# Order of the first loads on the sync queue in the gated-delta chunk phase, with a load helper that can issue a subset of its four transfers

A Trainium2 kernel in raw Bass, reviewed for correctness before it was run.

## The reference

~~~python
import jax, jax.numpy as jnp
from jax import lax
import numpy as np
D_MODEL = 1024
BATCH = 1
SEQ = 1024
DEPTH = 2
N_META = 16
CONV_WIDTH = 4
NORM_EPS = 1e-6
RG_WIDTH = 2 * D_MODEL
RG_BLOCK = 256
RG_BLOCKS = RG_WIDTH // RG_BLOCK
RG_C = 8.0
DN_HEAD_DIM = 128
DN_QK_HEADS = D_MODEL // DN_HEAD_DIM
DN_V_HEADS = 2 * DN_QK_HEADS
DN_QK_WIDTH = DN_QK_HEADS * DN_HEAD_DIM
DN_V_WIDTH = DN_V_HEADS * DN_HEAD_DIM
DN_CONV_CH = 2 * DN_QK_WIDTH + DN_V_WIDTH
DN_PROJ = DN_CONV_CH + DN_V_WIDTH + 4 * DN_V_HEADS
CHUNK = 64
N_A_LAYERS = (DEPTH + 1) // 2
N_B_LAYERS = DEPTH // 2
kernel_name = "hybrid_rglru_gdn_meta_encoder"
def rms_norm(x, w):
    xf = x.astype(jnp.float32)
    y = xf * lax.rsqrt(jnp.mean(xf * xf, axis=-1, keepdims=True) + NORM_EPS)
    return (y * w.astype(jnp.float32)).astype(x.dtype)
def l2_norm(x):
    return x * lax.rsqrt(jnp.sum(x * x, axis=-1, keepdims=True) + NORM_EPS)
def dwconv(x, w):
    k, c = w.shape
    return lax.conv_general_dilated(
        x, w.astype(x.dtype)[:, None, :], window_strides=(1,),
        padding=[((k - 1) // 2, k // 2)],
        dimension_numbers=("NWC", "WIO", "NWC"), feature_group_count=c)
def linear_recurrence(a, b):
    def combine(l, r):
        return l[0] * r[0], r[0] * l[1] + r[1]
    _, h = lax.associative_scan(combine, (a, b), axis=1)
    return h
def rglru_mixer(y, w_in, conv_w, conv_b, gate_w, gate_b, lam, w_out):
    bsz, t, _ = y.shape
    xb, zb = jnp.split(y @ w_in, 2, axis=-1)
    xb = dwconv(xb, conv_w) + conv_b.astype(y.dtype)
    xf = xb.astype(jnp.float32)
    xh = xb.reshape(bsz, t, RG_BLOCKS, RG_BLOCK)
    outs = []
    for d in range(2):
        gates = jnp.einsum("btnc,gncm->gbtnm", xh, gate_w[d].astype(y.dtype)) \
            + gate_b[d][:, None, None].astype(y.dtype)
        r = jax.nn.sigmoid(gates[0].astype(jnp.float32)).reshape(bsz, t, RG_WIDTH)
        i = jax.nn.sigmoid(gates[1].astype(jnp.float32)).reshape(bsz, t, RG_WIDTH)
        log_a = -RG_C * jax.nn.softplus(-lam[d].astype(jnp.float32)) * r
        a = jnp.exp(log_a)
        b = jnp.sqrt(-jnp.expm1(2.0 * log_a)) * (i * xf)
        if d == 1:
            h = jnp.flip(linear_recurrence(jnp.flip(a, 1), jnp.flip(b, 1)), 1)
        else:
            h = linear_recurrence(a, b)
        outs.append(h)
    o = (outs[0] + outs[1]) * jax.nn.silu(zb.astype(jnp.float32))
    return o.astype(y.dtype) @ w_out
def chunk_gated_delta(q, k, v, g, beta):
    c = q.shape[3]
    dv = v.shape[-1]
    incl = jnp.tril(jnp.ones((c, c), dtype=bool))
    strict = jnp.tril(jnp.ones((c, c), dtype=bool), -1)
    gc = jnp.cumsum(g, axis=-1)
    diff = gc[..., :, None] - gc[..., None, :]
    decay = jnp.exp(jnp.where(incl, diff, -jnp.inf))
    kb = k * beta[..., None]
    a_mat = jnp.where(strict, jnp.einsum("bhnid,bhnjd->bhnij", kb, k) * decay, 0.0)
    eye = jnp.eye(c, dtype=q.dtype)
    rhs = jnp.concatenate([v * beta[..., None], kb * jnp.exp(gc)[..., None]], axis=-1)
    sol = lax.linalg.triangular_solve(a_mat + eye, rhs, left_side=True, lower=True,
                                      unit_diagonal=True)
    u, w = sol[..., :dv], sol[..., dv:]
    qk = jnp.einsum("bhnid,bhnjd->bhnij", q, k) * decay
    q_dec = q * jnp.exp(gc)[..., None]
    k_tail = k * jnp.exp(gc[..., -1:] - gc)[..., None]
    g_tot = jnp.exp(gc[..., -1])
    def step(s, inp):
        u_n, w_n, qk_n, qd_n, kt_n, gt_n = inp
        v_new = u_n - jnp.einsum("bhck,bhkv->bhcv", w_n, s)
        o = jnp.einsum("bhck,bhkv->bhcv", qd_n, s) + jnp.einsum("bhcj,bhjv->bhcv", qk_n, v_new)
        s = s * gt_n[..., None, None] + jnp.einsum("bhck,bhcv->bhkv", kt_n, v_new)
        return s, o
    bsz, hh = q.shape[0], q.shape[1]
    s0 = jnp.zeros((bsz, hh, q.shape[-1], dv), q.dtype)
    xs = tuple(jnp.moveaxis(z, 2, 0) for z in (u, w, qk, q_dec, k_tail, g_tot))
    _, o = lax.scan(step, s0, xs)
    return jnp.moveaxis(o, 0, 2)
def delta_direction(q, k, v, g, beta, reverse):
    bsz, t, hh, _ = q.shape
    n_pad = (-t) % CHUNK
    arrs = [q, k, v, g, beta]
    if reverse:
        arrs = [jnp.flip(z, 1) for z in arrs]
    lo, hi = (0, n_pad) if reverse else (n_pad, 0)
    arrs = [jnp.pad(z, [(0, 0), (lo, hi)] + [(0, 0)] * (z.ndim - 2)) for z in arrs]
    tp = t + n_pad
    nc = tp // CHUNK
    qc, kc, vc = [z.reshape(bsz, nc, CHUNK, hh, -1).transpose(0, 3, 1, 2, 4) for z in arrs[:3]]
    gcn, bc = [z.reshape(bsz, nc, CHUNK, hh).transpose(0, 3, 1, 2) for z in arrs[3:]]
    o = chunk_gated_delta(qc, kc, vc, gcn, bc)
    o = o.transpose(0, 2, 3, 1, 4).reshape(bsz, tp, hh, -1)[:, lo:tp - hi]
    return jnp.flip(o, 1) if reverse else o
def deltanet_mixer(y, w_in, conv_w, a_log, dt_bias, norm_w, w_out):
    bsz, t, _ = y.shape
    proj = y @ w_in
    qkv, z, ab = jnp.split(proj, [DN_CONV_CH, DN_CONV_CH + DN_V_WIDTH], axis=-1)
    qkv = jax.nn.silu(dwconv(qkv, conv_w))
    q, k, v = jnp.split(qkv, [DN_QK_WIDTH, 2 * DN_QK_WIDTH], axis=-1)
    rep = DN_V_HEADS // DN_QK_HEADS
    q = l2_norm(q.reshape(bsz, t, DN_QK_HEADS, DN_HEAD_DIM).astype(jnp.float32)) * (DN_HEAD_DIM ** -0.5)
    k = l2_norm(k.reshape(bsz, t, DN_QK_HEADS, DN_HEAD_DIM).astype(jnp.float32))
    q = jnp.repeat(q, rep, axis=2)
    k = jnp.repeat(k, rep, axis=2)
    v = v.reshape(bsz, t, DN_V_HEADS, DN_HEAD_DIM).astype(jnp.float32)
    ab = ab.astype(jnp.float32)
    a_in = ab[..., :2 * DN_V_HEADS].reshape(bsz, t, 2, DN_V_HEADS)
    b_in = ab[..., 2 * DN_V_HEADS:].reshape(bsz, t, 2, DN_V_HEADS)
    g = -jnp.exp(a_log.astype(jnp.float32)) * jax.nn.softplus(a_in + dt_bias.astype(jnp.float32))
    beta = jax.nn.sigmoid(b_in)
    o_f = delta_direction(q, k, v, g[:, :, 0], beta[:, :, 0], reverse=False)
    o_b = delta_direction(q, k, v, g[:, :, 1], beta[:, :, 1], reverse=True)
    o = rms_norm(o_f + o_b, norm_w) * jax.nn.silu(z.reshape(bsz, t, DN_V_HEADS, DN_HEAD_DIM).astype(jnp.float32))
    return o.reshape(bsz, t, DN_V_WIDTH).astype(y.dtype) @ w_out
def setup_inputs(seed: int = 0) -> dict:
    key = jax.random.key(seed)
    ks = jax.random.split(key, 16)
    nrm = jax.random.normal
    f32 = jnp.float32
    a0 = jax.random.uniform(ks[8], (N_A_LAYERS, 2, RG_WIDTH), f32, 0.9, 0.999)
    dt = jax.random.uniform(ks[13], (N_B_LAYERS, 2, DN_V_HEADS), f32, 0.001, 0.1)
    return {
        "x": nrm(ks[0], (BATCH, SEQ, D_MODEL), f32),
        "meta_tokens": nrm(ks[1], (N_META, D_MODEL), f32),
        "norm_w": 1.0 + 0.1 * nrm(ks[2], (DEPTH, 2, D_MODEL), f32),
        "rg_w_in": nrm(ks[3], (N_A_LAYERS, D_MODEL, 2 * RG_WIDTH), f32) * D_MODEL ** -0.5,
        "rg_conv_w": nrm(ks[4], (N_A_LAYERS, CONV_WIDTH, RG_WIDTH), f32) * CONV_WIDTH ** -0.5,
        "rg_conv_b": 0.01 * nrm(ks[5], (N_A_LAYERS, RG_WIDTH), f32),
        "rg_gate_w": nrm(ks[6], (N_A_LAYERS, 2, 2, RG_BLOCKS, RG_BLOCK, RG_BLOCK), f32) * RG_BLOCK ** -0.5,
        "rg_gate_b": 0.1 * nrm(ks[7], (N_A_LAYERS, 2, 2, RG_BLOCKS, RG_BLOCK), f32),
        "rg_lambda": jnp.log(a0) - jnp.log1p(-a0),
        "rg_w_out": nrm(ks[9], (N_A_LAYERS, RG_WIDTH, D_MODEL), f32) * RG_WIDTH ** -0.5,
        "dn_w_in": nrm(ks[10], (N_B_LAYERS, D_MODEL, DN_PROJ), f32) * D_MODEL ** -0.5,
        "dn_conv_w": nrm(ks[11], (N_B_LAYERS, CONV_WIDTH, DN_CONV_CH), f32) * CONV_WIDTH ** -0.5,
        "dn_a_log": jnp.log(jax.random.uniform(ks[12], (N_B_LAYERS, 2, DN_V_HEADS), f32, 1.0, 16.0)),
        "dn_dt_bias": jnp.log(jnp.expm1(dt)),
        "dn_norm_w": 1.0 + 0.1 * nrm(ks[14], (N_B_LAYERS, DN_HEAD_DIM), f32),
        "dn_w_out": nrm(ks[15], (N_B_LAYERS, DN_V_WIDTH, D_MODEL), f32) * DN_V_WIDTH ** -0.5,
    }
def reference(x, meta_tokens, norm_w, rg_w_in, rg_conv_w, rg_conv_b, rg_gate_w, rg_gate_b,
              rg_lambda, rg_w_out, dn_w_in, dn_conv_w, dn_a_log, dn_dt_bias, dn_norm_w, dn_w_out):
    bsz = x.shape[0]
    meta = jnp.broadcast_to(meta_tokens.astype(x.dtype)[None], (bsz, N_META, x.shape[-1]))
    h = jnp.concatenate([meta, x], axis=1)
    for i in range(DEPTH):
        y = rms_norm(h, norm_w[i, 0])
        j = i // 2
        if i % 2 == 0:
            y = rglru_mixer(y, rg_w_in[j], rg_conv_w[j], rg_conv_b[j], rg_gate_w[j],
                            rg_gate_b[j], rg_lambda[j], rg_w_out[j])
        else:
            y = deltanet_mixer(y, dn_w_in[j], dn_conv_w[j], dn_a_log[j], dn_dt_bias[j],
                               dn_norm_w[j], dn_w_out[j])
        h = h + rms_norm(y, norm_w[i, 1])
    return h[:, N_META:]
_drawn_inputs = setup_inputs
def setup_inputs(seed=0):
    import zlib
    import numpy as np
    out = dict(_drawn_inputs(seed))
    spreads = {}
    factors = {}
    for name, (base, spread) in spreads.items():
        noise = np.random.default_rng([zlib.crc32(name.encode()), seed]).standard_normal(out[name].shape)
        drawn = base * np.exp(spread * noise) if base else spread * noise
        out[name] = __import__('jax').numpy.asarray(drawn.astype(out[name].dtype))
    for name, factor in factors.items():
        out[name] = (out[name] * factor).astype(out[name].dtype)
    return out
~~~

## The kernel before

This version passed the check below.

Parts that the change does not touch are left out, as marked.

~~~python
import math
from contextlib import ExitStack
import numpy as np
import concourse.bass as bass
from concourse import mybir
F32 = mybir.dt.float32
F32R = mybir.dt.float32r
ALU = mybir.AluOpType
ACT = mybir.ActivationFunctionType
P = 128
D = 1024
KT = D // P
SEQ, META = 1024, 16
T = SEQ + META
CH = 104
NC = T // CH
PIECES = [(0, 416), (416, 416), (832, 208)]
EVEN = [(0, 348), (348, 346), (694, 346)]
AB_PIECES = [(6, (0, 512)), (7, (512, 512)), (3, (1024, 16))]
CPB = 4
W = 2048
WT = W // P
RG_BLOCKS = 8
QK_HEADS = 8
V_HEADS = 16
EPS = 1e-6
LEVELS = 7
UNIT = KT * P
FIRST_COLUMNS = (W // 2, 0, W, W + P)
A_CONV, A_GATEB = 0, 64
B_NORM, B_CONVB, B_LAM, B_DNNORM = 0, 32, 48, 80
class Phase(ExitStack):
# ... lines 33 to 36 left out
    def semaphore(self, name):
        self.sems.append(self.enter_context(self.nc.semaphore(name)))
        return self.sems[-1]
    @property
    def passed(self):
        if not self._passed:
            self._passed.append(self.semaphore("passed"))
        return self._passed[0]
    def counter(self, name, per=0, start=1, ahead=0, given=0):
        self.counters.append(Sem(self.semaphore(name), per, start, ahead, given))
        return self.counters[-1]
    def block(self):
        if self.counters:
            with self.nc.Block() as block:
                def begin(e, which):
                    for k in self.counters[which::5]:
                        e.sem_inc(k.sem, k.start + k.given)
# ... lines 54 to 78 left out
def build(nc, x, meta_tokens, norm_w, rg_w_in, rg_conv_w, rg_conv_b, rg_gate_w, rg_gate_b, rg_lambda,
          rg_w_out, dn_w_in, dn_conv_w, dn_a_log, dn_dt_bias, dn_norm_w, dn_w_out, out):
    with ExitStack() as top:
        def sb(stack, name, shape, dt=F32, **side):
            return stack.enter_context(nc.sbuf_tensor(name, shape, dt, **side))
# ... lines 84 to 87 left out
        h_dram = nc.dram_tensor("h_scratch", (KT, P, T), F32, kind="Internal").ap()
        o_dram = nc.dram_tensor("o_scratch", (WT, P, T), F32, kind="Internal").ap()
        rows_dram = nc.dram_tensor("rows_scratch", (2, 2 * V_HEADS, T), F32, kind="Internal").ap()
        nq_dram = nc.dram_tensor("nq_scratch", (QK_HEADS, NC, CH, 8 * CH), F32, kind="Internal").ap()
        qk_dram = nc.dram_tensor("qk_scratch", (2 * QK_HEADS, P, T), F32, kind="Internal").ap()
        z_dram = nc.dram_tensor("z_scratch", (V_HEADS, P, T), F32, kind="Internal").ap()
        krow_dram = nc.dram_tensor("krow_scratch", (QK_HEADS, CH, NC * P), F32, kind="Internal").ap()
        vrow_dram = nc.dram_tensor("vrow_scratch", (QK_HEADS, CH, NC * 2 * P), F32, kind="Internal").ap()
        ps = top.enter_context(nc.psum_tensor("ps", [P, 8, 512], F32))
# ... lines 97 to 157 left out
def setup(nc, sb, ps, c, x, meta_tokens, norm_w, rg_conv_w, rg_conv_b, rg_gate_b, rg_lambda,
          dn_conv_w, dn_norm_w, ht):
    with Phase(nc) as s:
        prow = sb(s, "prow", [P, 3, P])
        ROWS = 4
# ... lines 163 to 165 left out
        sem = lambda n: s.semaphore(n)
# ... lines 167 to 328 left out
def norms(nc, sb, ps, c, tag, h_dram, yt, ysum, post, pre, yhi, ylo, out=None, h=None, ab=None, first=None,
          lead=None):
    par = c["par"]
    with Phase(nc) as s:
        ht = sb(s, tag + "_h", [P, KT, T]) if h is None else h
        sq = sb(s, tag + "_sq", [P, 2, T])
        RN, TMP = (1, 3) if lead else (2, 4)
        rn = sb(s, tag + "_rn", [P, RN, T])
        tmp = sb(s, tag + "_tmp", [P, TMP, T]) if pre is not None else None
        ROWS = 4
        orow = sb(s, tag + "_orow", [CH, ROWS, D]) if out is not None else None
        groups = ((0, NC),) if out is None else ((0, NC // 2), (NC // 2, NC))
        sem = lambda n: s.semaphore(tag + n)
# ... lines 342 to 496 left out
class Weights:
    def __init__(self, nc, sb, s, tag, parts, act_units=0, ahead=0, room=None, come=0, given=None):
# ... lines 499 to 506 left out
        self.split = s.counter(tag + "_w_split", per, 2, ahead, given)
    def load(self, e, n, j, *pairs, gone=0):
        e.wait_ge(self.split.sem, self.split.at(n, j - 1 - gone))
        hold(e, self.passed)
# ... lines 511 to 553 left out
def rg_loop(nc, sb, ps, c, yhi, ylo, room, w_in, gate_w, o_dram, w_out, y, ysum, twin, o_raw):
    with Phase(nc) as s:
# ... lines 556 to 567 left out
        S = lambda name, per=0, start=1: s.counter("rg_" + name, per, start)
# ... lines 569 to 580 left out
        o_in = [s.semaphore(f"rgo_o_in{k}") for k in range(WT - 2)]
        hi_done, lo_dve, lo_pool = (s.semaphore("rgo_" + name) for name in ("ohi", "olo_dve", "olo_pool"))
# ... lines 583 to 587 left out
        LAST = RG_BLOCKS - 1
        OPU = 4
        BY_POOL = range(5, 11)
        BY_DVE = [0, 1, 2, 3, 4, 11, 12, 13, 14, 15]
        DT = [(d, t) for d in (1, 0) for t in range(2)]
        X0, X1, G0, G1, Z0, Z1 = range(6)
        @block.sync
        def _(e):
# ... lines 596 to 618 left out
            def out_columns(n, j):
                wo.load(e, n, j, (lambda r: r.rearrange("p (k m) -> p k m", k=OPU),
                                  out_cols[:, j, :, bass.ds(n * 2 * P, 2 * P)]))
            def load(*ks):
                for k in ks:
                    e.dma_start(o_src[k], o_dram[k]).then_inc(o_in[k], 16)
# ... lines 625 to 889 left out
        def _(e):
            def taps_in(n):
                e.wait_ge(taps.sem, taps.at(n, 0))
                taps_of = par[:, 0, A_CONV:A_CONV + 64].rearrange("p (j t) -> p j t", t=WT)
                e.tensor_copy(dpar[:, :, :], taps_of[:, 1:4, bass.ds(n * 2, 2)]).then_inc(dpar_done.sem, 1)
                e.wait_ge(dpar_done.sem, dpar_done.at(n, 1))
            def convolve(n, t, these=(1, 2, 3)):
# ... lines 897 to 967 left out
def dn_project(nc, sb, ps, c, t, yhi, ylo, room, w_in, row_consts, rows_dram, qk_dram, krow_dram, vrow_dram, z_dram,
               nq_dram):
    AB, HD = 4 * V_HEADS, 2 * V_HEADS
    with Phase(nc) as s:
# ... lines 972 to 977 left out
        RING = 5
# ... lines 979 to 998 left out
        sem = lambda n: s.semaphore("ab_" + n)
# ... lines 1000 to 1004 left out
        S = lambda name, per=0, start=1: s.counter("dp_" + name, per, start)
# ... lines 1006 to 1021 left out
        OFF = (*FIRST_COLUMNS, 2 * W, 2 * W + P)
        MUL = (P, P, 2 * P, 2 * P, 2 * P, 2 * P)
# ... lines 1024 to 1027 left out
        def _(e):
            cols = w_in[0].rearrange("(k p) m -> p k m", p=P)
            gc_rows = rows_dram[1].rearrange("(d h) t -> d h t", d=2)
            def load(n, j):
                wt.load(e, n, j, (lambda r: r.rearrange("p (k m) -> p k m", k=KT),
                                  cols[:, :, bass.ds(n * MUL[j] + OFF[j], P)]))
# ... lines 1034 to 1041 left out
            def store_qk(n, i):
                e.wait_ge(normed.sem, normed.at(n, i + 1))
                hold(e, s.passed)
                e.dma_start(qk_dram.rearrange("a p t -> p a t")[:, bass.ds(n * 2 + i, 1), :],
                            qk[:, i:i + 1, :]).then_inc(qk_out[i].sem, 16)
            def store_rows(n, dram, rows, groups, done):
                e.wait_ge(row_done.sem, row_done.at(n, groups))
                hold(e, s.passed)
                e.dma_start(dram.rearrange("n c x -> c n x")[:, bass.ds(n, 1), :], rows).then_inc(done.sem, 16)
            def store_z(n, i):
                e.wait_ge(z_out.sem, z_out.at(n, 2 * i + 2))
                hold(e, s.passed)
                e.dma_start(z_dram.rearrange("a p t -> p a t")[:, bass.ds(n * 2 + i, 1), :],
                            zs[:, i:i + 1, :]).then_inc(z_st[i].sem, 16)
            def store_nq(n, *chunks):
                for k in chunks:
# ... lines 1058 to 1068 left out
            def turn(n, last, first=False):
                ahead = (lambda j: None) if last else (lambda j: load(n + 1, j))
                if not first:
                    load_decays(n)
                load(n, 4), load(n, 5)
                if first:
                    store_tables()
# ... lines 1076 to 1079 left out
                store_qk(n, 1)
                store_rows(n, krow_dram, krow.rearrange("c k m -> c (k m)").unsqueeze(1), 3, krow_out)
                store_nq(n, 0, 1)
                ahead(2)
# ... lines 1084 to 1086 left out
                ahead(3)
                store_rows(n, vrow_dram, vrow.rearrange("c k r m -> c (k r m)").unsqueeze(1), 8, vrow_out)
                store_nq(n, 6, 7, 8, 9)
                store_z(n, 1)
# ... lines 1091 to 1100 left out
        def _(e):
# ... lines 1102 to 1105 left out
            def turn(n, last):
                def strengths(*chunks):
                    for k in chunks:
                        e.wait_ge(nb_done.sem, nb_done.at(n, k + 1))
                        for d in range(2):
                            v = nq[k % RING][:, d, 0]
                            ins = e.tensor_tensor(v, v, bcol[:, d, step_of(k, d), :].unsqueeze(2)
                                                  .to_broadcast([CH, 2, CH]), ALU.mult)
                        ins.then_inc(nt_done.sem, 1)
# ... lines 1115 to 1126 left out
        def _(e):
# ... lines 1128 to 1148 left out
            def keys_by_tokens(n, q):
# ... lines 1150 to 1154 left out
                for i in range(min(4, NC - 4 * q)):
                    ins = e.transpose(ps[0:CH, 6 + q % 2, i * P:(i + 1) * P], qk[:, 0, cs(4 * q + i)],
                                      c["ident"][:, :])
                ins.then_inc(turned.sem, 1)
# ... lines 1159 to 1168 left out
            def products(n, k):
# ... lines 1170 to 1172 left out
                else:
                    e.wait_ge(raw_done.sem, raw_done.at(n, k - 1))
                e.matmul(ps[0:CH, 7 - k % 2, 0:2 * CH], qk[:, 0, cs(k)], qk[:, :, cs(k)], start=True, stop=True) \
                    .then_inc(gram.sem, 1)
            def strengths_by_tokens():
# ... lines 1178 to 1266 left out
        def _(e):
            e.wait_ge(pad_done.sem, pad_done.at(0, 1))
            def turn(n, first=False):
# ... lines 1270 to 1288 left out
                def square(i):
                    e.wait_ge(silu.sem, silu.at(n, i + 1))
                    if i == 0:
                        e.wait_ge(gm_done.sem, gm_done.at(n, 0))
                        e.wait_ge(picked.sem, picked.at(n, 0))
                    e.activation(sq[:, i, :], qk[:, i, :], ACT.Square, scale=0.5).then_inc(sq_done.sem, 1)
                def logs(i):
                    e.wait_ge(normed.sem, normed.at(n, i - 1))
# ... lines 1297 to 1312 left out
                def z(i):
                    e.wait_ge(tile.sem, tile.at(n, i + 5))
                    e.wait_ge(z_st[i].sem, z_st[i].at(n, 0))
                    for src, dst in even_parts(ps, 3 * i, zs[:, i, :]):
                        e.activation(dst, src, ACT.Tanh, scale=0.5).then_inc(z_tanh.sem, 1)
                def keys_out(q):
# ... lines 1319 to 1321 left out
                    k0, k1 = 4 * q, min(4 * q + 4, NC)
                    e.activation(krow[:, k0:k1, :].rearrange("p a m -> p (a m)"),
                                 ps[0:CH, 6 + q % 2, 0:(k1 - k0) * P], ACT.Copy).then_inc(row_done.sem, 1)
                def values_out(q):
                    e.wait_ge(turned.sem, turned.at(n, q + 4))
                    if q == 0:
                        e.wait_ge(vrow_out.sem, vrow_out.at(n, 0))
                    e.activation(vrow[:, 2 * q:2 * q + 2, :, :].rearrange("p a b m -> p (a b m)"),
                                 ps[0:CH, q % 3, :], ACT.Copy, scale=0.25).then_inc(row_done.sem, 1)
                def products_out(*chunks):
# ... lines 1332 to 1406 left out
        def _(e):
            conv_w = par[:, 2, :].rearrange("p (j t) -> p j t", t=32)
            def columns(n):
                e.wait_ge(nt_done.sem, nt_done.at(n, 0))
                e.tensor_copy(gcol[:, :, :, :], t["gc"][:, :, :, bass.ds(n * 2, 2)]).then_inc(cols_done.sem, 1)
                e.tensor_copy(bcol[:, :, :, :], t["beta"][:, :, :, bass.ds(n * 2, 2)]).then_inc(cols_done.sem, 1)
            def swaps():
                first = c["level_mask"][:, 0, :, 0:CH]
# ... lines 1415 to 1422 left out
            def inputs():
                e.wait_ge(consts_in, 32)
                e.wait_ge(ab_t, 1)
                for k0, k1 in ((0, 8), (8, NC)):
                    src = ps[0:CH, 6 + k0 // 8, 0:(k1 - k0) * AB].rearrange("p (k m) -> p k m", m=AB)
                    e.tensor_tensor(xa[:, k0:k1, :], src[:, :, 0:HD],
                                    consts[:, 0, :].unsqueeze(1).to_broadcast([CH, k1 - k0, HD]), ALU.add) \
                        .then_inc(dve, 1)
            def strengths():
# ... lines 1432 to 1435 left out
                for dd in range(2):
                    ea = consts[:, 2, dd * V_HEADS:(dd + 1) * V_HEADS].unsqueeze(1).to_broadcast([CH, NC, V_HEADS])
                    e.scalar_tensor_tensor(g_tok[:, dd, :, :], turned_d(spv, dd), -1.0, ea, ALU.mult, ALU.mult) \
                        .then_inc(dve, 1)
# ... lines 1440 to 1455 left out
            def turn(n, first=False):
                e.tensor_copy(dpar[:, :, 0:1], conv_w[:, :, bass.ds(n + 8, 1)]).then_inc(dpar_done.sem, 1)
                e.tensor_copy(dpar[:, :, 1:2], conv_w[:, :, bass.ds(n, 1)]).then_inc(dpar_done.sem, 1)
                e.tensor_copy(dpar[:, :, 2:4], conv_w[:, :, bass.ds(n * 2 + 16, 2)]).then_inc(dpar_done.sem, 1)
                if not first:
                    columns(n)
# ... lines 1462 to 1470 left out
                def norm(i):
                    e.wait_ge(rn_done.sem, rn_done.at(n, i + 1))
                    e.tensor_tensor(qk[:, i, :], qk[:, i, :], rn[:, i, :], ALU.mult).then_inc(normed.sem, 1)
                def z(i):
                    e.wait_ge(z_tanh.sem, z_tanh.at(n, 2 * i + 2))
                    for src, dst in even_parts(ps, 3 * i, zs[:, i, :]):
                        e.scalar_tensor_tensor(dst, dst, 1.0, src, ALU.add, ALU.mult).then_inc(z_out.sem, 1)
                def differences(*chunks):
# ... lines 1479 to 1487 left out
                def systems(*chunks):
                    for k in chunks:
# ... lines 1490 to 1493 left out
                        if k >= 2:
                            e.wait_ge(qkt_done.sem, qkt_done.at(n, k - 1))
                        e.tensor_tensor(gm[:, b], raw[:, k].unsqueeze(1).to_broadcast([CH, 2, 2, CH]),
                                        c["gram_mask"][:, :, :, :], ALU.mult).then_inc(gm_done.sem, 1)
                        e.wait_ge(gm_done.sem, gm_done.at(n, k + 1))
                        e.wait_ge(e_done.sem, e_done.at(n, k + 1))
                        e.wait_ge(nq_out[k % RING].sem, nq_out[k % RING].at(n, 16 * (k // RING)))
                        for q, done in enumerate((nb_done, qkt_done)):
                            e.tensor_tensor(nq[k % RING][:, :, q],
                                            gm[:, b, :, q, :].unsqueeze(2).to_broadcast([CH, 2, 2, CH]),
                                            ex[:, k], ALU.mult).then_inc(done.sem, 1)
                def pairs():
                    e.tensor_tensor(near, raw[:, :, 0, :], t["swap"].unsqueeze(1).to_broadcast([CH, NC, CH]),
                                    ALU.mult).then_inc(picked.sem, 1)
                    e.wait_ge(picked.sem, picked.at(n, 1))
                    e.tensor_reduce(next_to, near, mybir.AxisListType.X, ALU.add).then_inc(picked.sem, 1)
                    e.wait_ge(picked.sem, picked.at(n, 2))
                    for d in range(2):
                        order = slice(None) if d == 0 else slice(None, None, -1)
                        v = t["pair"][:, d, :, bass.ds(n * 2, 2)]
                        e.tensor_tensor(v, v, next_to[:, order].unsqueeze(2).to_broadcast([CH, NC, 2]), ALU.mult) \
                            .then_inc(picked.sem, 1)
                if first:
# ... lines 1517 to 1548 left out
def dn_chunks(nc, sb, ps, c, tabs, qk_dram, krow_dram, vrow_dram, z_dram, nq_dram, rows_dram, o_dram,
              w_out, placed, base, y, ysum, asq):
    PAIRS = NC // 2
    TURNS = QK_HEADS // 2
    STEPS = 2 * NC
    SLOTS = LEVELS + 2
    YS, ZS = LEVELS + 1, LEVELS + 1
    PIECES_AT = {0: (0, 0), 2: (0, 1), 3: (0, 2), 4: (0, 3), 5: (1, 0), 6: (1, 1), 7: (1, 2), 8: (1, 3)}
    LN_AT, EXP_AT, SCALE_AT, GATE_AT = [3, 4, 5, 6, 8], [2, 3, 4, 5, 7], [3, 4, 5, 6, 8], [4, 5, 6, 7, 8]
    m4 = 4 * CH
    with Phase(nc) as s:
# ... lines 1560 to 1563 left out
        head = {k: sb(s, "head_" + k, [P if k == "gt" else CH, 2, 2, NC, 2])
                for k in ("eg", "tail", "gt", "beta", "pair")}
        krow = sb(s, "krow", [CH, 2, NC, P])
        v_at = (nc.sbuf_base + 31) // 32 * 32
        vrow = sb(s, "vrow", [CH, 2, NC, 2, P])
        nhr = sb(s, "nhr", [CH, 4, 4, CH], F32R)
        uu, zz = sb(s, "uu", [CH, 2, 4, CH], F32R), sb(s, "zz", [CH, 2, 4, CH], F32R)
        pp = sb(s, "pp", [CH, 2, 2, 4, CH], F32R)
        twos = sb(s, "twos", [CH, 2, 4 * CH + 2], F32R)
        q_at = (nc.sbuf_base + 31) // 32 * 32
        qk = sb(s, "c_qk", [P, 2, 2, T])
        z_at = (nc.sbuf_base + 31) // 32 * 32
        zs = sb(s, "c_zs", [P, 2, 2, T])
        o_at = (nc.sbuf_base + 31) // 32 * 32
        vo = sb(s, "c_vo", [P, 2, 2, T])
# ... lines 1579 to 1581 left out
        LAST, OPU = TURNS - 1, 4
        K, V, Q, Z, O, N = ([at + 4 * T * i for i in range(n)] for at, n in (
            (base + 4 * T * (KT + 2), 2), (v_at, 10), (q_at, 4), (z_at, 4), (o_at, 4), (n_at, 8)))
        assert K[1] + 4 * T <= v_at and V[9] + 4 * T <= q_at
        EARLY, MIDDLE = (0, 1, 2, 3), (4, 5)
        ORDER = (0, 1, 12, 13, 2, 3, 4, 5, 6, 7, 8, 9, 10, 11, 14, 15)
# ... lines 1588 to 1594 left out
        S = lambda name, per=0, start=1: s.counter("dn_" + name, per, start)
        each = lambda name, k=1: S(name, k * STEPS)
        eye_done, heads = S("eye"), S("heads", 12)
        qk_in, krow_in, vrow_in, z_in = ([S(f"{name}_in{i}", 16, 16) for i in (0, 1)]
                                         for name in ("qk", "krow", "vrow", "z"))
        c_in = [S(f"c_in{i}", 16 * STEPS, 16) for i in (0, 1)]
        nq_in, nt_done = [S(f"nq_in{i}", 64, 16) for i in range(NC)], each("nt", 2)
# ... lines 1602 to 1608 left out
        o_in = [s.semaphore(f"dno_o_in{k}") for k in range(12)]
        hi_done, lo_done = s.semaphore("dno_ohi"), s.semaphore("dno_olo")
# ... lines 1611 to 1619 left out
        def nth(g, i, k):
            return g // 2 * 2 * k + 2 * i + g % 2 + 1
        def inner(g, first):
            return g // NC * (NC - 1) + g % NC + (0 if first else 1)
        def late(g):
            return g // NC * PAIRS + g % NC - PAIRS + 1
        def both(g, v):
            a, b = chunk(g, 0), chunk(g, 1)
            return v[:, a:b + 1:b - a] if a < b else v[:, a:(b - 1 if b else None):b - a]
        def period(p, steps, pre, inverse, state, finish, final, extra=lambda *_: None):
            lo, hi = steps
            for l in range(SLOTS):
                for g in (2 * p, 2 * p + 1):
                    if lo <= g < hi:
                        inverse(g, l + 1)
                for g in (2 * p + 2, 2 * p + 3):
                    if lo <= g < hi:
                        pre(g, l)
                if l in PIECES_AT:
                    g = 2 * p - 2 + PIECES_AT[l][0]
                    if lo <= g < hi:
                        state(g, PIECES_AT[l][1])
                g = {6: 2 * p - 2, 1: 2 * p - 3}.get(l)
                if g is not None and lo <= g < hi and g % NC >= PAIRS:
                    finish(g)
                if p >= 6 and p % PAIRS in (1, 2):
                    final((p - 6) // PAIRS, SLOTS * (p % PAIRS - 1) + l)
                extra(p, l)
        def turn(n, last, tables, *parts, extra=lambda *_: None):
            for p in range(3, 2 * PAIRS + 3):
                if p % PAIRS == 3 and not (last and p > PAIRS):
                    tables(p // PAIRS + 1)
                period(p, (0, STEPS if last else STEPS + 8), *parts, extra=extra)
        def program(e, tables, make, extra):
            parts = make(0)
            tables(0, 0)
            for p in (-1, 0, 1, 2):
                period(p, (0, 2 * p + 4), *parts)
            with e.Fori(0, TURNS - 1) as n:
                turn(n, False, lambda h: tables(n, h), *make(n))
            turn(LAST, True, lambda h: tables(LAST, h), *make(LAST), extra=extra)
        nothing = lambda *_: None
        @block.sync
        def _(e):
            rows = rows_dram[0].rearrange("(d h) t -> d h t", d=2)
            def load(n, h):
                i = h % 2
                if h >= 2:
                    e.wait_ge(om.sem, om.at(n, (h - 2) * NC + NC))
                    e.wait_ge(kt_done.sem, kt_done.at(n, (h - 2) * NC + NC))
                    e.wait_ge(gated.sem, gated.at(n, (h - 2) * 5 + 5))
                hold(e, s.passed)
                e.dma_start(qk[:, i], qk_dram.rearrange("a p t -> p a t")[:, bass.ds(n * 4 + 2 * h, 2), :]) \
                    .then_inc(qk_in[i].sem, 16)
                e.dma_start(krow[:, i].rearrange("c k m -> c (k m)").unsqueeze(1),
                            krow_dram.rearrange("n c x -> c n x")[:, bass.ds(n * 2 + h, 1), :]) \
                    .then_inc(krow_in[i].sem, 16)
                e.dma_start(vrow[:, i].rearrange("c k r m -> c (k r m)").unsqueeze(1),
                            vrow_dram.rearrange("n c x -> c n x")[:, bass.ds(n * 2 + h, 1), :]) \
                    .then_inc(vrow_in[i].sem, 16)
                e.dma_start(zs[:, i], z_dram.rearrange("a p t -> p a t")[:, bass.ds(n * 4 + 2 * h, 2), :]) \
                    .then_inc(z_in[i].sem, 16)
            def store(n, h):
                e.wait_ge(gated.sem, gated.at(n, 5 * h + 5))
                hold(e, s.passed)
                e.dma_start(o_dram.rearrange("a p t -> p a t")[:, bass.ds(n * 4 + 2 * h, 2), :], vo[:, h]) \
                    .then_inc(o_out[h].sem, 16)
            def load_systems(n, g):
                if g >= NC:
                    e.wait_ge(om.sem, om.at(n, g - NC + 1))
                hold(e, s.passed)
                for d in range(2):
                    src = nq_dram.rearrange("n k c (d x) -> c n k d x", d=2)
                    e.dma_start(nq[:, g % NC, d].rearrange("c q r i -> c (q r i)").unsqueeze(1),
                                src[:, bass.ds(n * 2 + g // NC, 1), chunk(g, d), d, :]).then_inc(nq_in[g % NC].sem, 16)
            def decay_rows(n, g):
                b = g % 2
                if g >= 2:
                    e.wait_ge(om.sem, om.at(n, g - 1))
                hold(e, s.passed)
                for d in range(2):
                    src = rows[d][bass.ds(n * 4 + g // NC * 2, 2), cs(g, d)]
                    e.dma_start(qd[:, b, 2 * d:2 * d + 2, :], src.partition_broadcast(P)) \
                        .then_inc(c_in[b].sem, 16)
            out_cols = w_out[0].rearrange("(u k p) m -> p u k m", p=P, k=OPU)
            def out_columns(n, j):
                wo.load(e, n, j, (lambda r: r.rearrange("p (k m) -> p k m", k=OPU),
                                  out_cols[:, j, :, bass.ds(n * 2 * P, 2 * P)]))
            def out_rows(*ks):
                for k in ks:
                    e.dma_start(o_src[k], o_dram[k]).then_inc(o_in[k], 16)
            def turn(n, last):
                for p in range(3, 2 * PAIRS + 3):
                    if p == 8 and not last:
                        store(n, 0)
                        load(n, 2)
                    if p == 7 and last:
                        out_columns(0, 0), out_columns(0, 1)
                        for i in range(2):
                            e.wait_ge(o_out[i].sem, o_out[i].at(LAST, 0))
                        e.wait_ge(om.sem, om.at(LAST, NC))
                        e.wait_ge(kt_done.sem, kt_done.at(LAST, NC))
                        out_rows(0, 1)
                    for g in (2 * p + 4, 2 * p + 5):
                        if not last or g < STEPS:
                            load_systems(n, g)
                    for g in (2 * p, 2 * p + 1):
                        if not last or g < STEPS:
                            decay_rows(n, g)
                    if p == 8 and last:
                        e.wait_ge(om.sem, om.at(LAST, NC + PAIRS))
                        out_rows(2, 3)
                if not last:
                    store(n, 1)
                    load(n, 3)
            for g in (0, 1):
                load_systems(0, g)
            load(0, 0)
            for g in range(2, NC):
                load_systems(0, g)
            for g in range(6):
                decay_rows(0, g)
                if g == 1:
                    load(0, 1)
            with e.Fori(0, TURNS - 1) as n:
                turn(n, False)
            turn(LAST, True)
            e.wait_ge(tb_done.sem, tb_done.at(LAST, STEPS))
            out_rows(4, 5)
            e.wait_ge(om.sem, om.at(LAST, STEPS))
            e.wait_ge(kt_done.sem, kt_done.at(LAST, STEPS))
            out_rows(6, 7)
            out_columns(0, 2)
            out_rows(8, 9, 10, 11)
            out_columns(0, 3)
            with e.Fori(1, KT // 2) as n:
                for j in range(4):
                    out_columns(n, j)
        @block.gpsimd
        def _(e):
            eye = c["ident"][0:CH, 0:CH].unsqueeze(1).to_broadcast([CH, 4, CH])
            for b in range(2):
                e.tensor_copy(twos[:, b, 0:m4].rearrange("p (m i) -> p m i", m=4), eye).then_inc(eye_done.sem, 1)
            def make(n):
                def pre(g, l):
                    if l != 2 + 2 * (g % 2):
                        return
                    v, eyes = nq[:, g % NC, :, 0], c["ident"][0:CH, 0:CH].unsqueeze(1).unsqueeze(1)
                    eyes = eyes.to_broadcast([CH, 2, 2, CH])
                    e.wait_ge(nq_in[g % NC].sem, nq_in[g % NC].at(n, 32 * (g // NC + 1)))
                    if g >= 4:
                        e.wait_ge(zm.sem, zm.at(n, nth(g - 4, 0, ZS)))
                    e.tensor_tensor(D4(nhr[:, g % 4, :, :]), v, eyes, ALU.add).then_inc(nt_done.sem, 1)
                    e.wait_ge(nt_done.sem, nt_done.at(n, 2 * g + 1))
                    e.tensor_tensor(v, v, eyes, ALU.subtract).then_inc(nt_done.sem, 1)
                def inverse(g, l):
                    if l != LEVELS:
                        return
                    b = g % 2
                    e.wait_ge(zev.sem, zev.at(n, nth(g, LEVELS - 1, LEVELS)))
                    if g >= 2:
                        e.wait_ge(tb_done.sem, tb_done.at(n, g - 1))
                    e.tensor_tensor(uu[:, b, :, :], zz[:, b, :, :].bitcast(F32), eye, ALU.add) \
                        .then_inc(u_done.sem, 1)
                def state(g, piece):
                    if piece != 0:
                        return
                    b, i = g % 2, par_of(g)
                    e.wait_ge(c_in[b].sem, c_in[b].at(n, 32 * (g // 2 + 1)))
                    if g % NC == 0:
                        e.wait_ge(qk_in[i].sem, qk_in[i].at(n, 16 * (g // STEPS + 1)))
                        e.wait_ge(krow_in[i].sem, krow_in[i].at(n, 16 * (g // STEPS + 1)))
                    for d in range(2):
                        ins = e.tensor_tensor(qd[:, b, 2 * d:2 * d + 2, :], qd[:, b, 2 * d:2 * d + 2, :],
                                              qk[:, i, 1, cs(g, d)].unsqueeze(1).to_broadcast([P, 2, CH]),
                                              ALU.mult)
                    ins.then_inc(qd_done.sem, 1)
                    if g >= 2 and (g - 2) % NC != NC - 1:
                        e.wait_ge(sm.sem, sm.at(n, inner(g - 2, False)))
                    for d in range(2):
                        ins = e.tensor_tensor(kt[:, b, 2 * d:2 * d + 2, :],
                                              krow[:, i, chunk(g, d), :].unsqueeze(1).to_broadcast([CH, 2, P]),
                                              head["tail"][:, i, d, g % NC, :].unsqueeze(2).to_broadcast([CH, 2, P]),
                                              ALU.mult)
                    ins.then_inc(kt_done.sem, 1)
                def final(h, l):
# ... lines 1806 to 1809 left out
                    e.wait_ge(scaled.sem, scaled.at(n, 5 * h + q + 1))
                    e.wait_ge(z_in[h].sem, z_in[h].at(n, 16))
                    e.tensor_tensor(vo[:, h, :, v], vo[:, h, :, v], zs[:, h, :, v], ALU.mult).then_inc(gated.sem, 1)
                return pre, inverse, state, nothing, final
            def weights(p, l):
# ... lines 1815 to 1823 left out
        def _(e):
            e.wait_ge(eye_done.sem, eye_done.at(0, 2))
            MS = (3, 2, 1, 0)
            def widened(bank, m, lhs, rhs):
                if m == 0:
                    return e.matmul(ps[0:CH, bank, 0:CH], lhs, rhs, start=True, stop=True)
                o = ps[0:CH, bank, (m - 1) * CH:(m + 1) * CH].rearrange("p (a i) -> p a i", a=2)
                return e.matmul(o, lhs, rhs.unsqueeze(1).to_broadcast([CH, 2, CH]), start=True, stop=True)
            def make(n):
                def inverse(g, l):
# ... lines 1834 to 1870 left out
                def state(g, piece):
                    b, i = g % 2, par_of(g)
                    first, final = g % NC == 0, g % NC == NC - 1
                    if piece == 0:
                        if first:
                            return
                        if g % NC == 1:
                            e.wait_ge(qk_in[i].sem, qk_in[i].at(n, 16 * (g // STEPS + 1)))
                        e.wait_ge(snew.sem, snew.at(n, inner(g - 1, False)))
                        e.wait_ge(oacc.sem, oacc.at(n, g))
                        for d in range(2):
                            ins = e.matmul(ps[0:CH, 6, d * 2 * P:(d + 1) * 2 * P], qk[:, i, 0, cs(g, d)],
                                           st[:, b, 2 * d:2 * d + 2, :], start=True, stop=True)
                        ins.then_inc(ksm.sem, 1)
                    elif piece == 1:
                        if first:
                            e.wait_ge(vrow_in[i].sem, vrow_in[i].at(n, 16 * (g // STEPS + 1)))
                            if g:
                                e.wait_ge(vn_done.sem, vn_done.at(n, g))
# ... lines 1890 to 1892 left out
                        for m in range(4):
                            rhs = vrow[:, i, chunk(g, m // 2), m % 2, :] if first else rr[:, m, :]
                            ins = e.matmul(ps[0:CH, 7, m * P:(m + 1) * P], tb[:, b, m, :], rhs,
                                           start=True, stop=True)
# ... lines 1897 to 1928 left out
            def first_rows(p, l):
                if p != 2 * PAIRS or l not in (0, 2, 4, 8):
                    return
                k = (0, 2, 4, 8).index(l)
# ... lines 1933 to 1970 left out
        def _(e):
# ... lines 1972 to 2024 left out
            HIGH_AT = {(8, 1): (0,), (8, 3): (1,), (8, 5): (12,), (8, 7): (13,), (9, 1): (2,), (9, 3): (3,),
# ... lines 2026 to 2032 left out
            with e.Fori(0, KT // 2) as n:
                row = lambda t: y[:, bass.ds(n * 2 + t, 1), :].rearrange("p a t -> p (a t)")
                for t in range(2):
                    if t == 0:
# ... lines 2037 to 2048 left out
        def _(e):
            def tables(n, h):
# ... lines 2051 to 2054 left out
                for d in range(2):
                    e.tensor_scalar(head["pair"][:, i, d], tabs["pair"][:, d, :, bass.ds(n * 4 + 2 * h, 2)],
                                    tabs["alone"][:, d:d + 1], None, ALU.add).then_inc(heads.sem, 1)
                for name in ("tail", "gt", "beta", "eg"):
                    src = tabs[name][:, :, :, bass.ds(n * 4 + 2 * h, 2)]
                    if name == "eg":
                        ins = e.tensor_scalar(head[name][:, i], src, -0.5, None, ALU.mult)
# ... lines 2062 to 2064 left out
            def make(n):
                def pre(g, l):
# ... lines 2067 to 2075 left out
                    e.tensor_tensor(twos[:, b, :].rearrange("p (d x) -> p d x", d=2)[:, :, 0:2 * CH]
                                    .rearrange("p d (r i s) -> p d r i s", r=2, s=2)[:, :, :, :, 0],
                                    c["level_mask"][:, 0, 0, 0:CH:2].unsqueeze(1).unsqueeze(1)
                                    .to_broadcast([CH, 2, 2, CH // 2]),
                                    head["pair"][:, par_of(g), :, g % NC, :].unsqueeze(3)
                                    .to_broadcast([CH, 2, 2, CH // 2]), ALU.mult).then_inc(twos_done.sem, 1)
                def inverse(g, l):
                    b = g % 2
                    Y4 = ps[0:CH, 2 * b, 0:m4].rearrange("p (m i) -> p m i", m=4)
                    eye = c["ident"][0:CH, 0:CH].unsqueeze(1).to_broadcast([CH, 4, CH])
                    if l <= LEVELS + 1:
                        e.wait_ge(ym.sem, ym.at(n, nth(g, l - 1, YS)))
                    if l < LEVELS:
                        e.tensor_tensor(D4(pp[:, b, l % 2, :, :]), D4(Y4),
                                        c["level_mask"][:, l, :, 0:CH].unsqueeze(2).to_broadcast([CH, 2, 2, CH]),
                                        ALU.mult).then_inc(yev.sem, 1)
                    elif l == LEVELS:
# ... lines 2093 to 2102 left out
                def state(g, piece):
                    b, i, k = g % 2, par_of(g), g % NC
                    if piece == 0 and k:
                        e.wait_ge(ksm.sem, ksm.at(n, inner(g, True)))
                        e.wait_ge(vm.sem, vm.at(n, g))
                        for m in range(4):
                            d, r = m // 2, m % 2
                            ins = e.scalar_tensor_tensor(rr[:, m, :], ps[0:CH, 6, m * P:(m + 1) * P],
                                                         head["eg"][:, i, d, k, r:r + 1],
                                                         vrow[:, i, chunk(g, d), r, :], ALU.mult, ALU.add)
                        ins.then_inc(r_done.sem, 1)
                    elif piece == 2:
# ... lines 2115 to 2145 left out
            LOW_AT = {(8, 2): (0,), (8, 4): (1,), (8, 6): (12,), (8, 8): (13,), (9, 2): (2,), (9, 4): (3,),
# ... lines 2147 to 2160 left out
_OUT = (1, SEQ, D)
_INS = ["x", "meta_tokens", "norm_w", "rg_w_in", "rg_conv_w", "rg_conv_b", "rg_gate_w", "rg_gate_b",
        "rg_lambda", "rg_w_out", "dn_w_in", "dn_conv_w", "dn_a_log", "dn_dt_bias", "dn_norm_w", "dn_w_out"]
def kernel(**inputs):
# ... lines 2165 to 2168 left out
    for name in _INS:
        a = np.ascontiguousarray(inputs[name])
        arrays[f"in_{name}"] = a
        args.append(nc.dram_tensor(f"in_{name}", a.shape, mybir.dt.from_np(a.dtype), kind="ExternalInput").ap())
    args.append(nc.dram_tensor("out_0", _OUT, F32, kind="ExternalOutput").ap())
# ... lines 2174 to 2177 left out
~~~

## The change

The first chunk steps need their systems, values and decay rows early, while the gate input `z` and the second head pair are needed much later. `load` gains an optional list of names, so that one head pair's four transfers can be issued separately. The opening sequence on the sync queue then fetches `vrow`, the first decay rows and `qk`/`krow` ahead of the remaining systems. It moves `z` and the second head pair behind decay rows 2 and 3, so the first steps are not held up by bytes used several periods later.

~~~diff
--- before.py
+++ after.py
@@ -1661,25 +1661,30 @@
         nothing = lambda *_: None
         @block.sync
         def _(e):
             rows = rows_dram[0].rearrange("(d h) t -> d h t", d=2)
-            def load(n, h):
+            def load(n, h, *which):
                 i = h % 2
                 if h >= 2:
                     e.wait_ge(om.sem, om.at(n, (h - 2) * NC + NC))
                     e.wait_ge(kt_done.sem, kt_done.at(n, (h - 2) * NC + NC))
                     e.wait_ge(gated.sem, gated.at(n, (h - 2) * 5 + 5))
                 hold(e, s.passed)
-                e.dma_start(qk[:, i], qk_dram.rearrange("a p t -> p a t")[:, bass.ds(n * 4 + 2 * h, 2), :]) \
-                    .then_inc(qk_in[i].sem, 16)
-                e.dma_start(krow[:, i].rearrange("c k m -> c (k m)").unsqueeze(1),
-                            krow_dram.rearrange("n c x -> c n x")[:, bass.ds(n * 2 + h, 1), :]) \
-                    .then_inc(krow_in[i].sem, 16)
-                e.dma_start(vrow[:, i].rearrange("c k r m -> c (k r m)").unsqueeze(1),
-                            vrow_dram.rearrange("n c x -> c n x")[:, bass.ds(n * 2 + h, 1), :]) \
-                    .then_inc(vrow_in[i].sem, 16)
-                e.dma_start(zs[:, i], z_dram.rearrange("a p t -> p a t")[:, bass.ds(n * 4 + 2 * h, 2), :]) \
-                    .then_inc(z_in[i].sem, 16)
+                which = which or ("qk", "krow", "vrow", "z")
+                if "qk" in which:
+                    e.dma_start(qk[:, i], qk_dram.rearrange("a p t -> p a t")[:, bass.ds(n * 4 + 2 * h, 2), :]) \
+                        .then_inc(qk_in[i].sem, 16)
+                if "krow" in which:
+                    e.dma_start(krow[:, i].rearrange("c k m -> c (k m)").unsqueeze(1),
+                                krow_dram.rearrange("n c x -> c n x")[:, bass.ds(n * 2 + h, 1), :]) \
+                        .then_inc(krow_in[i].sem, 16)
+                if "vrow" in which:
+                    e.dma_start(vrow[:, i].rearrange("c k r m -> c (k r m)").unsqueeze(1),
+                                vrow_dram.rearrange("n c x -> c n x")[:, bass.ds(n * 2 + h, 1), :]) \
+                        .then_inc(vrow_in[i].sem, 16)
+                if "z" in which:
+                    e.dma_start(zs[:, i], z_dram.rearrange("a p t -> p a t")[:, bass.ds(n * 4 + 2 * h, 2), :]) \
+                        .then_inc(z_in[i].sem, 16)
             def store(n, h):
                 e.wait_ge(gated.sem, gated.at(n, 5 * h + 5))
                 hold(e, s.passed)
                 e.dma_start(o_dram.rearrange("a p t -> p a t")[:, bass.ds(n * 4 + 2 * h, 2), :], vo[:, h]) \
@@ -1731,17 +1736,18 @@
                         out_rows(2, 3)
                 if not last:
                     store(n, 1)
                     load(n, 3)
-            for g in (0, 1):
-                load_systems(0, g)
-            load(0, 0)
+            load_systems(0, 0), load_systems(0, 1)
+            load(0, 0, "vrow")
+            decay_rows(0, 0), decay_rows(0, 1)
+            load(0, 0, "qk", "krow")
             for g in range(2, NC):
                 load_systems(0, g)
-            for g in range(6):
-                decay_rows(0, g)
-                if g == 1:
-                    load(0, 1)
+            decay_rows(0, 2), decay_rows(0, 3)
+            load(0, 0, "z")
+            load(0, 1)
+            decay_rows(0, 4), decay_rows(0, 5)
             with e.Fori(0, TURNS - 1) as n:
                 turn(n, False)
             turn(LAST, True)
             e.wait_ge(tb_done.sem, tb_done.at(LAST, STEPS))
~~~

## The check

The check is the build for the chip, then a run in the instruction-level simulator with its race detector on. The run must end, and the outputs must be finite and agree with the reference within bounds. The ways it can end:

A. it passes
B. a data race: two accesses to the same memory (SBUF, PSUM or DRAM) that nothing orders, a PSUM bank conflict among them
C. a semaphore race: a wait that different increments can meet, or an increment or clear that is not ordered with a wait and can change what the wait sees
D. deadlock or hang: instructions wait on each other for ever, whether the build finds the cycle, the simulator stops, or the run times out
E. NaN or inf turns up in an output or on the way
F. wrong values: finite, but they differ from the reference by more than the check allows
G. a read of memory that was never written or still holds another tile's data, or an access out of bounds
H. the build refuses the kernel: no space, an operand or instruction that the hardware rules do not allow, or a check of the builder such as low-precision accumulation
I. the chip stops the program with an error

## The review, before the run

Only the sync engine's prologue in `dn_chunks` and `load` change. The loops call `load(n, 2)` and `load(n, 3)` with no names, so `which or ("qk", "krow", "vrow", "z")` selects all four as before. `which` is a tuple, so `"z" in which` tests whole names.

**Deadlock, the main risk.** A wait on the sync engine stops every transfer behind it. `load(0, 0, "z")` and `load(0, 1)` used to precede every `om` wait. They now follow `decay_rows(0, 2)` and `decay_rows(0, 3)`, which wait for `om.at(0, 1)` and `om.at(0, 2)`. So steps g=0 and g=1 must finish without `z` of pair 0 and without any of pair 1.

- `period` runs state g=0 and g=1 at p=1, since `g = 2 * p - 2 + PIECES_AT[l][0]`. By the end of p=1 every engine has asked for at most pre(5), inverse(3) and state(1).
- pre(5) needs `nq_in[5]`. `load_systems` for 0..9 is issued before the first `om` wait, and for g < NC it has no wait of its own.
- state(0) and state(1) need `c_in[0]` and `c_in[1]` at 32, `qk_in[0]`, `krow_in[0]` and `vrow_in[0]`. All are issued earlier and without an `om` wait, because `decay_rows` waits only when `g >= 2`.
- In the code shown, `z_in[0]` is waited for only in gpsimd `final`, and `final` starts at p=6.
- Pair 1 is first touched at g=10, whose state is also at p=6. `tables(n, 1)` at p=5 or earlier reads resident tables, not these loads.
- `decay_rows(0, 4)` and `(0, 5)` need om 3 and 4, from steps 2 and 3. Those steps need decay rows 2 and 3 and systems 2 and 3, all already issued.

No cycle appears.

**Counts.** Each of the eight pair loads is still issued once, adding 16 to its own semaphore: `qk_in`, `krow_in`, `vrow_in`, `z_in`, each for i=0,1. Decay rows 0..5 are each issued once, two transfers of 16, so every step adds the 32 that `32 * (g // 2 + 1)` expects. Systems 0..9 add 32 each. The loops therefore start from the same values. No counter is created, so `begin` is unchanged.

**Completion order.** The DMA page of the Trainium skill says transfers from one issuing engine need not complete in issue order. The consumers do not rely on that order:
- gpsimd `state` waits on `c_in`, `qk_in` and `krow_in`;
- the tensor engine waits on `vrow_in` at `first` and on `qk_in` at `g % NC == 1`;
- the vector engine reads `vrow` for k>0 behind `vm.at(n, g)`, which follows the tensor engine's `vrow_in` wait.

Step 0 returns from piece 0 before reading `qk` on the tensor engine. Issuing `vrow` before `qk` exposes no unguarded read.

**Two transfers on one semaphore.** Decay rows g and g+2 share `c_in[b]`. The wait on `om.at(n, g - 1)` still separates them, and step g-2 consumed the full count first.

**Reuse.** The prologue writes fresh slots. The first overwrite is `load(0, 2)`, behind `om` NC, `kt_done` NC and `gated` 5. `gated` follows the `z_in[0]` wait, so the later `z` transfer is complete and observed before its slot is overwritten.

**DRAM sources.** `rows_dram`, `vrow_dram` and the others come from the preceding phase. The prologue already read every one of these tensors before any `om` wait, so the earlier issue needs no new ordering.

**`hold`.** Its body is not shown. It runs three times for pair 0 instead of once. It is already called repeatedly inside loops with the same semaphore, so two extra calls should be harmless.

**Shapes and numerics.** Every access pattern, dtype and arithmetic instruction is the same text as before.

Least trust: `z` and `load(0, 1)` standing behind the `om` waits. It holds by the schedule above, with a margin from p=1 to p=6.

A 94%, B 1.5%, C 1%, D 2%, E 0.2%, F 0.5%, G 0.4%, H 0.3%, I 0.1%.
Forecast: A.

## The result

The version passed the check. It also gave the right result on a Trainium2 chip.

## An earlier try

An earlier version of this change deadlocked:

~~~text
DeadlockException: Deadlock detected!
simulate(): machine quiescent with 22 timeline(s) still parked — deadlock:
  core 0 I-14481: parked on SemWait { wait: SyncWait { sync_type: semaphore, id: 173, ant_name: Some("dn_om"), wait_mode: sem_ge_imm, wait_value: Some(3), wait_reg: None }, receive_overhead_ns: 8 }
  core 0 I-14483: parked on DeviceAcquire { device: Engine { engine: Activation, component: WAIT_STAGE }, role: OTHER, parts: DeviceParts { mask: 65535, mode: 0 } }
  core 0 I-15977: parked on SemWait { wait: SyncWait { sync_type: semaphore, id: 169, ant_name: Some("dn_sm"), wait_mode: sem_ge_imm, wait_value: Some(3), wait_reg: None }, receive_overhead_ns: 11 }
  core 0 I-6803: parked on SemWait { wait: SyncWait { sync_type: semaphore, id: 173, ant_name: Some("dn_om"), wait_mode: sem_ge_imm, wait_value: Some(3), wait_reg: None }, receive_overhead_ns: 0 }
  core 0 I-7661: parked on SemWait { wait: SyncWait { sync_type: semaphore, id: 191, ant_name: Some("dn_nq_in4"), wait_mode: sem_ge_imm, wait_value: Some(48), wait_reg: None }, receive_overhead_ns: 8 }
[cut]
~~~

From that version to this one:

~~~diff
--- before.py
+++ after.py
@@ -1735,26 +1735,24 @@
                         e.wait_ge(om.sem, om.at(LAST, NC + PAIRS))
                         out_rows(2, 3)
                 if not last:
                     store(n, 1)
                     load(n, 3)
             load_systems(0, 0), load_systems(0, 1)
             load(0, 0, "vrow")
             decay_rows(0, 0), decay_rows(0, 1)
             load(0, 0, "qk", "krow")
-            load_systems(0, 2), load_systems(0, 3)
+            for g in range(2, NC):
+                load_systems(0, g)
             decay_rows(0, 2), decay_rows(0, 3)
-            load_systems(0, 4), load_systems(0, 5)
-            decay_rows(0, 4), decay_rows(0, 5)
-            for g in range(6, NC):
-                load_systems(0, g)
             load(0, 0, "z")
             load(0, 1)
+            decay_rows(0, 4), decay_rows(0, 5)
             with e.Fori(0, TURNS - 1) as n:
                 turn(n, False)
             turn(LAST, True)
             e.wait_ge(tb_done.sem, tb_done.at(LAST, STEPS))
             out_rows(4, 5)
             e.wait_ge(om.sem, om.at(LAST, STEPS))
             e.wait_ge(kt_done.sem, kt_done.at(LAST, STEPS))
             out_rows(6, 7)
             out_columns(0, 2)
~~~

## Which parts matter

Each of these was run through the same check:

- the change without its part at lines 1672 to 1681 (from `e.dma_start(qk[:, i], qk_dram.rearrange("a p t -> p a t")[:, bass.ds(n`) of the kernel before: failed with a data race ("RaceCondition: Single-core race (core 0) / WRITE(c_qk) without proper synchronization with prior op WRITE(c_qk) that updates dn_qk_in0 to 32, but this WRITE only waited on dn_qk_in0 >= 0 since its last clear or decrement (9 increments before that are not counted). Both are SDMA packets (numbered per (queue, engine) ring, over the whole run, in the order their producers registered them): prior is packets on HWDGE queue of SP (qSPDynamicHW) engines 0,1,2,3,4,5,6,7,8,9,10,11,12,13,14,15 (#367 on engine 0); current is packets on HWDGE queue of SP (qSPDynamic")
- the change without its part at lines 1735 to 1743 (from `for g in (0, 1):`) of the kernel before: passed the check

## Why

The risk is the sync engine's program order. A wait there holds back every transfer written after it, and the new prologue puts waits among first loads. An earlier try deadlocked in this area, so the two orders can be compared.

**Systems ahead of the first `om` wait.** `decay_rows(0, 3)` waits for `om.at(n, g - 1)`, which is `om.at(0, 2)`: steps 0 and 1 done.

- In the earlier try the sync order was systems 2 and 3, decay rows 2 and 3, then `load_systems(0, 4), load_systems(0, 5)`. System 4 stood behind the wait for step 1.
- On gpsimd, period p=1 runs `pre` for g=4 and 5 (`2 * p + 2`, `2 * p + 3`). `pre(4)` fires at l=2 (`l != 2 + 2 * (g % 2)`) and waits for `nq_in[4]`.
- The gpsimd work for step 1 comes later in that period: `PIECES_AT` puts `(1, 0)` at l=5. That piece scales `qd` and fills `kt` for g=1.
- So sync waited for step 1, step 1 needed gpsimd's piece at l=5, gpsimd stood at `pre(4)` at l=2, and `pre(4)` needed a load that sync had not reached.

The message fits. `dn_om` waits for 3, which is two steps above a start of 1. `dn_nq_in4` waits for 48, which is its start of 16 plus the 32 of two transfers.

This version issues `for g in range(2, NC):` with `load_systems(0, g)` before `decay_rows(0, 2), decay_rows(0, 3)`. `load_systems` waits on `om` only when `g >= NC`, so all ten systems go out before any `om` wait. Nothing that steps 0 and 1 ask for in the code shown is behind a wait for those steps. By the same reading, putting system 4 back behind `decay_rows(0, 3)` would restore the cycle; that alone was not run.

**`z` and pair 1 behind `om.at(0, 2)`.** In the code shown `z_in[0]` is first waited for in `final`, which starts at p=6. Pair 1 belongs to steps from g=10, whose state pieces start at `2 * p - 2` = 10, again p=6. The wait in front of them is met by step 1, at p=1. `decay_rows(0, 4)` and `(0, 5)` wait for steps 2 and 3, whose systems and decay rows are issued above.

**One transfer per buffer.** `load(0, 0, ...)` is now called three times, so the `if` tests must keep each buffer to one write. With those lines put back to the four unguarded transfers and the rest of the change kept, the check reported a data race: a WRITE of `c_qk` against a prior WRITE of `c_qk` "that updates dn_qk_in0 to 32". That fits a `load` that accepts names but issues all four transfers on each call. With the tests, pair 0 gets one transfer per buffer and each semaphore gets 16, as before.

**Reuse of `qd`.** `decay_rows(0, 2)` refills the slot that step 0 used. `om.at(0, 1)` still stands in front of it, and each refill adds the 32 that `c_in[b].at(n, 32 * (g // 2 + 1))` expects.

**The helper alone.** With the prologue left as it was and the new `load` kept, the check passed. The helper changes nothing for calls without names.

Not settled: the tensor engine's wait on `qd` and the body of `hold` are left out of the listing, and the deadlock message is cut after five of 22 timelines. How much later `z` or pair 1 could be issued was not run. No time is given, so any gain in speed is not shown.

## On a chip

This version also gave the right result on a Trainium2 chip, so the pass is not left to the simulator alone. The Trainium skill's page "DMA: Bandwidth & Descriptors" says transfers from one issuing engine need not finish in issue order; in the code shown each consumer waits for the full count on that buffer's own semaphore, or, as the vector engine does for `vrow`, stands behind an engine that did, so the new order relies on no such order.

## The review in hindsight

The forecast was right. The deciding step was the bound "By the end of p=1 every engine has asked for at most pre(5), inverse(3) and state(1)", set against "`load_systems` for 0..9 is issued before the first `om` wait". That is the property the earlier try lacked.

One slip and one matter of emphasis remain. "Least trust" went to `z` and `load(0, 1)`, which have about five periods to spare. The tight place in the earlier try was the systems: `pre(4)` falls in the same period as the step that `decay_rows(0, 3)` waits for. The review listed the systems as needed but did not work out that gpsimd meets `pre(4)` at l=2, before step 1's piece at l=5; with all ten systems issued first, its conclusion did not need that.

The review also said "The prologue writes fresh slots" and named `load(0, 2)` as the first overwrite. `decay_rows(0, 2)` already refills `qd` slot 0 inside the prologue. The paragraph on `c_in[b]` quoted the wait that guards it, so the conclusion stands.

## What to carry to other kernels

When loads are reordered on one in-order queue, list for each wait on that queue what must run before it is met, including look-ahead work that other engines do first in their own program order. Every transfer on that queue that this work needs must be issued above the wait; in the earlier try systems 4 to 9 stood behind `decay_rows(0, 3)`, and it deadlocked. When a load helper is split into partial calls, check that each buffer is still written once and each semaphore still gets its old total, since a repeated transfer showed up as a data race.
